# Last FFN down-projection: one wide matmul over the high and low halves of g for the latent segment, with the two partial sums added on the vector engine

A Trainium2 kernel in raw Bass, reviewed for correctness before it was run.

## The reference

~~~python
import math
import jax
import jax.numpy as jnp
from jax import lax
import numpy as np
D_MODEL = 1024
BATCH = 1
SEQ = 256
DEPTH = 2
GRID_W = 64
CTX_LEN = 256
N_MOD = 9
SC_WIDTH = 512
SC_KSIZE = 3
ML_HEADS = 4
ML_DQK = 128
ML_DV = 256
ML_CHUNK = 64
ML_QK_W = ML_HEADS * ML_DQK
ML_V_W = ML_HEADS * ML_DV
DA_HEADS = 4
DA_HALF = 64
DA_DV = 2 * DA_HALF
DA_QK_W = DA_HEADS * 2 * DA_HALF
DA_V_W = DA_HEADS * DA_DV
Q_BLOCK = 128
ROPE_BASE = 10000.0
FFN_HIDDEN = 2816
ALPHA = (2 * DEPTH) ** 0.25
BETA = (8 * DEPTH) ** -0.25
LN_EPS = 1e-5
kernel_name = 'hybrid_conv_mlstm_diffattn_prefix_block'
def mixer_split_sizes():
    return (SC_WIDTH, SC_WIDTH, SC_WIDTH,
            ML_QK_W, ML_QK_W, ML_V_W, ML_V_W, 4 * ML_HEADS,
            DA_QK_W, DA_QK_W, DA_V_W,
            D_MODEL, D_MODEL, D_MODEL)
def split_cols(z):
    idx = np.cumsum(mixer_split_sizes())[:-1].tolist()
    return jnp.split(z, idx, axis=-1)
def layer_norm(x, g, b):
    xf = x.astype(jnp.float32)
    mu = jnp.mean(xf, axis=-1, keepdims=True)
    var = jnp.mean(jnp.square(xf - mu), axis=-1, keepdims=True)
    return ((xf - mu) * lax.rsqrt(var + LN_EPS) * g + b).astype(x.dtype)
def rms_norm(x, g):
    xf = x.astype(jnp.float32)
    return (xf * lax.rsqrt(jnp.mean(jnp.square(xf), axis=-1, keepdims=True) + LN_EPS) * g).astype(x.dtype)
def post_norm(h, delta, g, b):
    return layer_norm(ALPHA * h + delta, g, b)
def modulate(h, shift, scale):
    return h * (1.0 + scale) + shift
def swiglu(u, w_up, w_down):
    a, v = jnp.split(u @ w_up, 2, axis=-1)
    return (jax.nn.silu(a) * v) @ w_down
def centred_depthwise_conv(z, w):
    k, ch = w.shape
    return lax.conv_general_dilated(z, w[:, None, :].astype(z.dtype), window_strides=(1,),
                                    padding=[(k // 2, k // 2)],
                                    dimension_numbers=('NWC', 'WIO', 'NWC'),
                                    feature_group_count=ch)
def axial_rope_tables(row_ids, col_ids, rot_dim):
    n_freq = rot_dim // 4
    inv = ROPE_BASE ** (-jnp.arange(n_freq, dtype=jnp.float32) / n_freq)
    ang = jnp.concatenate([row_ids[:, None] * inv, col_ids[:, None] * inv], axis=-1)
    return jnp.cos(ang), jnp.sin(ang)
def apply_rope(x, cos, sin):
    x1, x2 = jnp.split(x.astype(jnp.float32), 2, axis=-1)
    return jnp.concatenate([x1 * cos - x2 * sin, x1 * sin + x2 * cos], axis=-1).astype(x.dtype)
def to_heads(a, n_heads):
    b, t, _ = a.shape
    return a.reshape(b, t, n_heads, -1).transpose(0, 2, 1, 3)
def from_heads(a):
    b, h, t, d = a.shape
    return a.transpose(0, 2, 1, 3).reshape(b, t, h * d)
def flip_t(a):
    return jnp.flip(a, axis=2)
def mlstm_chunk_scan(q, k, v, log_i, log_f, state):
    b, h, t, _ = q.shape
    dv = v.shape[-1]
    n_chunks = t // ML_CHUNK
    def chunks(a):
        return jnp.moveaxis(a.reshape(b, h, n_chunks, ML_CHUNK, *a.shape[3:]), 2, 0)
    lower = jnp.tril(jnp.ones((ML_CHUNK, ML_CHUNK), dtype=bool))
    def step(carry, xs):
        C, n, m = carry
        qc, kc, vc, ic, fc = xs
        bcum = jnp.cumsum(fc, axis=-1)
        d_log = jnp.where(lower, bcum[..., :, None] - bcum[..., None, :] + ic[..., None, :], -jnp.inf)
        m_inter = bcum + m[..., None]
        m_t = jnp.maximum(m_inter, jnp.max(d_log, axis=-1))
        w_inter = jnp.exp(m_inter - m_t)
        s = jnp.einsum('bhtd,bhsd->bhts', qc, kc).astype(jnp.float32) * jnp.exp(d_log - m_t[..., None])
        num = w_inter[..., None] * jnp.einsum('bhtd,bhde->bhte', qc, C) + jnp.einsum('bhts,bhse->bhte', s, vc)
        den = w_inter * jnp.einsum('bhtd,bhd->bht', qc, n) + jnp.sum(s, axis=-1)
        h_out = num / jnp.maximum(jnp.abs(den), jnp.exp(-m_t))[..., None]
        b_end = bcum[..., -1]
        g_log = b_end[..., None] - bcum + ic
        m_new = jnp.maximum(b_end + m, jnp.max(g_log, axis=-1))
        a_prev = jnp.exp(b_end + m - m_new)
        kw = kc * jnp.exp(g_log - m_new[..., None])[..., None]
        C_new = a_prev[..., None, None] * C + jnp.einsum('bhsd,bhse->bhde', kw, vc)
        n_new = a_prev[..., None] * n + jnp.sum(kw, axis=2)
        return (C_new, n_new, m_new), h_out
    state, hs = lax.scan(step, state, (chunks(q), chunks(k), chunks(v), chunks(log_i), chunks(log_f)))
    return jnp.moveaxis(hs, 0, 2).reshape(b, h, t, dv), state
def mlstm_inputs(mq, mk, mv, mg):
    b, t, _ = mg.shape
    g = mg.astype(jnp.float32).reshape(b, t, 4, ML_HEADS).transpose(2, 0, 3, 1)
    gates = (g[0], g[1], jax.nn.log_sigmoid(g[2]), jax.nn.log_sigmoid(g[3]))
    return (to_heads(mq, ML_HEADS), to_heads(mk, ML_HEADS) * (ML_DQK ** -0.5), to_heads(mv, ML_HEADS), gates)
def bidir_mlstm(q, k, v, gates, state_fwd, state_bwd):
    i_f, i_b, lf_f, lf_b = gates
    h_f, st_f = mlstm_chunk_scan(q, k, v, i_f, lf_f, state_fwd)
    h_b, st_b = mlstm_chunk_scan(flip_t(q), flip_t(k), flip_t(v), flip_t(i_b), flip_t(lf_b), state_bwd)
    return h_f + flip_t(h_b), st_f, st_b
def da_heads(a):
    b, t, _ = a.shape
    return a.reshape(b, t, DA_HEADS, 2, DA_HALF).transpose(0, 2, 3, 1, 4)
def diff_attend(q, k, v, lam):
    s = jnp.einsum('bhjqd,bhjkd->bhjqk', q, k).astype(jnp.float32) * (DA_HALF ** -0.5)
    p = jax.nn.softmax(s, axis=-1)
    w = p[:, :, 0] - lam * p[:, :, 1]
    return jnp.einsum('bhqk,bhkd->bhqd', w.astype(v.dtype), v)
def diff_head_out(o, g, lam_init):
    return from_heads(rms_norm(o, g) * (1.0 - lam_init))
def token_mixer(u, uc, cos, sin, w_in, b_in, conv_w, w_sc, w_ml, w_da, w_o, lam, lam_init, da_g, need_ctx):
    (sb, scg, sx, mq, mk, mv, mo, mg, dq, dk, dv, gs, gm, gd) = split_cols(u @ w_in + b_in)
    (sbc, scc, sxc, mqc, mkc, mvc, moc, mgc, dqc, dkc, dvc, gsc, gmc, gdc) = split_cols(uc @ w_in + b_in)
    y_sc = sb * centred_depthwise_conv(scg * sx, conv_w)
    ql, kl, vl, gl = mlstm_inputs(mq, mk, mv, mg)
    qcm, kcm, vcm, gcm = mlstm_inputs(mqc, mkc, mvc, mgc)
    bsz = ql.shape[0]
    zero = (jnp.zeros((bsz, ML_HEADS, ML_DQK, ML_DV), jnp.float32),
            jnp.zeros((bsz, ML_HEADS, ML_DQK), jnp.float32),
            jnp.zeros((bsz, ML_HEADS), jnp.float32))
    hc_ml, st_f, st_b = bidir_mlstm(qcm, kcm, vcm, gcm, zero, zero)
    hl_ml, _, _ = bidir_mlstm(ql, kl, vl, gl, st_f, st_b)
    y_ml = jax.nn.sigmoid(mo) * from_heads(hl_ml).astype(mo.dtype)
    q_l = apply_rope(da_heads(dq), cos, sin)
    k_l = apply_rope(da_heads(dk), cos, sin)
    v_l = to_heads(dv, DA_HEADS)
    k_c = da_heads(dkc)
    v_c = to_heads(dvc, DA_HEADS)
    k_all = jnp.concatenate([k_l, k_c], axis=3)
    v_all = jnp.concatenate([v_l, v_c], axis=2)
    _, nh, _, t, dh = q_l.shape
    nb = t // Q_BLOCK
    q_blocks = q_l.reshape(bsz, nh, 2, nb, Q_BLOCK, dh).transpose(3, 0, 1, 2, 4, 5)
    o_blocks = lax.map(lambda qb: diff_attend(qb, k_all, v_all, lam), q_blocks)
    o_l = o_blocks.transpose(1, 2, 0, 3, 4).reshape(bsz, nh, t, DA_DV)
    y_da = diff_head_out(o_l, da_g, lam_init)
    y = (jax.nn.sigmoid(gs) * (y_sc @ w_sc) + jax.nn.sigmoid(gm) * (y_ml @ w_ml)
         + jax.nn.sigmoid(gd) * (y_da @ w_da)) @ w_o
    if not need_ctx:
        return y, None
    yc_sc = sbc * centred_depthwise_conv(scc * sxc, conv_w)
    yc_ml = jax.nn.sigmoid(moc) * from_heads(hc_ml).astype(moc.dtype)
    yc_da = diff_head_out(diff_attend(da_heads(dqc), k_c, v_c, lam), da_g, lam_init)
    yc = (jax.nn.sigmoid(gsc) * (yc_sc @ w_sc) + jax.nn.sigmoid(gmc) * (yc_ml @ w_ml)
          + jax.nn.sigmoid(gdc) * (yc_da @ w_da)) @ w_o
    return y, yc
def setup_inputs(seed: int = 0) -> dict:
    key = jax.random.key(seed)
    ks = iter(jax.random.split(key, 32))
    def nrm(shape, s):
        return jax.random.normal(next(ks), shape, jnp.float32) * s
    n_in = sum(mixer_split_sizes())
    f_off = 3 * SC_WIDTH + 2 * ML_QK_W + 2 * ML_V_W + 2 * ML_HEADS
    forget_bias = jnp.tile(jnp.linspace(3.0, 6.0, ML_HEADS, dtype=jnp.float32), 2)
    return {
        'x': nrm((BATCH, SEQ, D_MODEL), 1.0),
        'c': nrm((BATCH, D_MODEL), 1.0),
        'ctx': nrm((BATCH, CTX_LEN, D_MODEL), 1.0),
        'c_ctx': nrm((D_MODEL,), 1.0),
        'w_ada': nrm((DEPTH, D_MODEL, N_MOD * D_MODEL), 0.5 * D_MODEL ** -0.5),
        'b_ada': nrm((DEPTH, N_MOD * D_MODEL), 0.02),
        'ln_g': 1.0 + nrm((DEPTH, 3, D_MODEL), 0.02),
        'ln_b': nrm((DEPTH, 3, D_MODEL), 0.02),
        'ffn1_up': nrm((DEPTH, D_MODEL, 2 * FFN_HIDDEN), D_MODEL ** -0.5),
        'ffn1_down': nrm((DEPTH, FFN_HIDDEN, D_MODEL), BETA * FFN_HIDDEN ** -0.5),
        'ffn2_up': nrm((DEPTH, D_MODEL, 2 * FFN_HIDDEN), D_MODEL ** -0.5),
        'ffn2_down': nrm((DEPTH, FFN_HIDDEN, D_MODEL), BETA * FFN_HIDDEN ** -0.5),
        'w_in': nrm((DEPTH, D_MODEL, n_in), D_MODEL ** -0.5),
        'b_in': nrm((DEPTH, n_in), 0.02).at[:, f_off:f_off + 2 * ML_HEADS].add(forget_bias),
        'conv_w': nrm((DEPTH, SC_KSIZE, SC_WIDTH), SC_KSIZE ** -0.5),
        'w_sc': nrm((DEPTH, SC_WIDTH, D_MODEL), BETA * SC_WIDTH ** -0.5),
        'w_ml': nrm((DEPTH, ML_V_W, D_MODEL), BETA * ML_V_W ** -0.5),
        'w_da': nrm((DEPTH, DA_V_W, D_MODEL), BETA * DA_V_W ** -0.5),
        'w_o': nrm((DEPTH, D_MODEL, D_MODEL), BETA * D_MODEL ** -0.5),
        'lam_q1': nrm((DEPTH, DA_HALF), 0.1),
        'lam_k1': nrm((DEPTH, DA_HALF), 0.1),
        'lam_q2': nrm((DEPTH, DA_HALF), 0.1),
        'lam_k2': nrm((DEPTH, DA_HALF), 0.1),
        'da_norm_g': 1.0 + nrm((DEPTH, DA_DV), 0.02),
    }
def reference(x, c, ctx, c_ctx, w_ada, b_ada, ln_g, ln_b, ffn1_up, ffn1_down, ffn2_up, ffn2_down,
              w_in, b_in, conv_w, w_sc, w_ml, w_da, w_o, lam_q1, lam_k1, lam_q2, lam_k2, da_norm_g):
    n_tok = x.shape[1]
    ROWS = n_tok // GRID_W
    row_ids = jnp.repeat(jnp.arange(ROWS, dtype=jnp.float32), GRID_W)
    col_ids = jnp.tile(jnp.arange(GRID_W, dtype=jnp.float32), ROWS)
    cos, sin = axial_rope_tables(row_ids, col_ids, DA_HALF)
    h, hc = x, ctx
    for l in range(DEPTH):
        last = l == DEPTH - 1
        mods = jnp.split((jax.nn.silu(c) @ w_ada[l] + b_ada[l])[:, None, :], N_MOD, axis=-1)
        mods_c = jnp.split(jax.nn.silu(c_ctx) @ w_ada[l] + b_ada[l], N_MOD, axis=-1)
        h = post_norm(h, 0.5 * mods[2] * swiglu(modulate(h, mods[0], mods[1]), ffn1_up[l], ffn1_down[l]),
                      ln_g[l, 0], ln_b[l, 0])
        hc = post_norm(hc, 0.5 * mods_c[2] * swiglu(modulate(hc, mods_c[0], mods_c[1]), ffn1_up[l], ffn1_down[l]),
                       ln_g[l, 0], ln_b[l, 0])
        lam_init = 0.8 - 0.6 * math.exp(-0.3 * l)
        lam = (jnp.exp(jnp.sum(lam_q1[l].astype(jnp.float32) * lam_k1[l].astype(jnp.float32)))
               - jnp.exp(jnp.sum(lam_q2[l].astype(jnp.float32) * lam_k2[l].astype(jnp.float32))) + lam_init)
        y, yc = token_mixer(modulate(h, mods[3], mods[4]), modulate(hc, mods_c[3], mods_c[4]), cos, sin,
                            w_in[l], b_in[l], conv_w[l], w_sc[l], w_ml[l], w_da[l], w_o[l],
                            lam, lam_init, da_norm_g[l], not last)
        h = post_norm(h, mods[5] * y, ln_g[l, 1], ln_b[l, 1])
        h = post_norm(h, 0.5 * mods[8] * swiglu(modulate(h, mods[6], mods[7]), ffn2_up[l], ffn2_down[l]),
                      ln_g[l, 2], ln_b[l, 2])
        if not last:
            hc = post_norm(hc, mods_c[5] * yc, ln_g[l, 1], ln_b[l, 1])
            hc = post_norm(hc, 0.5 * mods_c[8] * swiglu(modulate(hc, mods_c[6], mods_c[7]), ffn2_up[l], ffn2_down[l]),
                           ln_g[l, 2], ln_b[l, 2])
    return h
_drawn_inputs = setup_inputs
def setup_inputs(seed=0):
    import zlib
    import numpy as np
    out = dict(_drawn_inputs(seed))
    spreads = {}
    factors = {'lam_q1': 3.371, 'lam_k1': 8.0, 'lam_q2': 8.0, 'lam_k2': 8.0, 'da_norm_g': 45.346}
    for name, (base, spread) in spreads.items():
        noise = np.random.default_rng([zlib.crc32(name.encode()), seed]).standard_normal(out[name].shape)
        drawn = base * np.exp(spread * noise) if base else spread * noise
        out[name] = jnp.asarray(drawn.astype(out[name].dtype))
    for name, factor in factors.items():
        out[name] = (out[name] * factor).astype(out[name].dtype)
    return out
~~~

## The kernel before

This version passed the check below.

Parts that the change does not touch are left out, as marked.

~~~python
import math
import numpy as np
import concourse.bass as bass
from concourse import mybir
F32 = mybir.dt.float32
F32R = mybir.dt.float32r
ACT = mybir.ActivationFunctionType
ALU = mybir.AluOpType
AXX = mybir.AxisListType.X
P = 128
D = 1024
KD = D // P
SEG = 256
TOK = 2 * SEG
TT = TOK // P
DEPTH = 2
FH = 2816
KF = FH // P
N_IN = 9232
MG_COL = 4608
GRID_W = 64
HEADS = 4
DQK = 128
DA_HALF = 64
ALPHA = (2 * DEPTH) ** 0.25
EPS = 1e-5
N_MOD = 9
MODT = N_MOD * KD
DOWN_K = [range(0, 6), range(6, 12), range(12, 17), range(17, 22)]
LAST_K = [range(0, 6), range(6, 12), range(12, 18), range(18, 22)]
RAW = 2
RAW_LATE = 4
SPLIT = 4
CH_UP, CH_DOWN, CH_PROJ, CH_WO = 2 * KF, 4 * KD, 48, KD
BLOCK = 4 * P
FOLDS = 8
ADA_BLOCKS = N_MOD * D // BLOCK
SEC = {"sb": 0, "cg": 4, "sx": 8, "mq": 12, "mk": 16, "mv": 20, "mo": 28,
       "dq": 36, "dk": 40, "dv": 44, "gs": 48, "gm": 56, "gd": 64}
ADA_OF = {(0, "up0"): 4, (0, "down0"): 13, (0, "up1"): 16, (1, "up0"): 25, (1, "down0"): 34}
UP_BODIES, DOWN_BODIES = KF // 2, KD // 2
ADA_UP = UP_BODIES - 2
ADA_BEGIN = {(0, "up0"): 1, (0, "up1"): 2, (1, "up0"): 2}
ADA_DOWN = {0: 3, 1: 2}
PEELED = 4
ADA_STEP = {0: 0, 1: 1, 2: 2, 4: 3}
assert ADA_OF[1, "up0"] + ADA_UP == ADA_OF[1, "down0"] == DEPTH * ADA_BLOCKS - ADA_DOWN[1]
NORMS = 3 * DEPTH
LAG = (0, 0, 2, 4)
STAGE_SPLITS = [(b, j) for b in range(4) for j in range(4 if b < 2 else 3)]
STATS_AFTER, SPREAD_AFTER = 2, 4
CENTRED_WO = (3, 4, 0, 1, 2, 5, 6, 7)
POOL_TILES = (4, 5, 6)
DEFERRED = 5
WIDE = SEG + 2
ITEM = [[0], [1], [2, 3], [4, 5], [6, 7]]
ITEM_OF = [0, 1, 2, 2, 3, 3, 4, 4]
CTX, LAT = (0, slice(0, SEG)), (1, slice(SEG, TOK))
def is_wo(n):
    return n % 3 == 2
def seg_order(n):
    if n >= 5:
        return [LAT]
    return [LAT, CTX] if n == 4 else [CTX, LAT]
def pivot_tiles(n):
    return 3 if is_wo(n) else 6
def full_tiles(n):
    return 4 if is_wo(n) else 6
def branch_index(n, k, order):
    full = full_tiles(n)
    return k if k < full else full + order * (KD - full) + k - full
def branches(n):
    return branch_index(n, KD - 1, len(seg_order(n)) - 1) + 1
def centre_index(n, k):
    return CENTRED_WO.index(k) if is_wo(n) else k
def before(n, count, first=1):
    return sum(count(m) for m in range(first, n))
def halves_done(n):
    return before(n + 1, lambda m: (4 if is_wo(m) else 8) * (len(seg_order(m)) - 1))
# ... lines 80 to 93 left out
def xn_count(n, order, k):
    return items_before(n, 1) + len(ITEM) * order + ITEM_OF[k] + 1
def in_col(tile):
    return tile * P + (16 if tile >= 36 else 0)
def bias_at(layer, tile):
    if layer == 0:
        return 2, tile
    return (2, 72 + tile) if tile < 36 else (3, tile - 36)
GATES_BEHIND = (0, 4, 5, 8)
def proj_order(layer):
# ... lines 104 to 134 left out
ORDERS = [proj_order(layer) for layer in range(DEPTH)]
ROPES = [step[1] for step in ORDERS[0] if step[0] == "rope"]
EVAC_ENGINE = {"mq": "act", "mk": "dve", "mv": "dve", "cg": "act", "sx": "dve", "sb": "dve",
               "mo": "act", "dv": "dve", "dq": "act", "dk": "act"}
VALUES = {"mv": 0, "dv": 2}
X_ONLY = {"cg", "sx", "sb", "mq", "mo", "dq"}
# ... lines 141 to 176 left out
GATE_ORDERS = [gate_order(layer) for layer in range(DEPTH)]
GATE_KN = {"gs": KD, "gm": KD, "gd": KD, "sc": 4, "ml": 8, "da": 4}
GATE_CHUNKS = [[step for step in order if step[0] in GATE_KN] for order in GATE_ORDERS]
# ... lines 180 to 182 left out
PLANS, PROJ_R, PROJ_A, PROJ_D = zip(*(proj_plan(order) for order in ORDERS))
NTH_PROJ = {v[1]: k for k, v in PLANS[0].items()}
FIRST_ML = sum(step[0] in EVAC_ENGINE for step in ORDERS[0][:ORDERS[0].index(("ml_s", 0, 0))])
BESIDE_ML = range(FIRST_ML - 3, FIRST_ML + 5 * HEADS)
assert [NTH_PROJ[n] for n in (FIRST_ML - 5, FIRST_ML - 4)] == [("mv", 6), ("mv", 7)] and FIRST_ML % 4 == 3
FIRST_AFTER = (0, 1, 3, 5)
X_FIRST = ORDERS[0][4:ORDERS[0].index(("mk", 0))]
PROJ_BANK = [n % (2 if n in BESIDE_ML else 4) for n in range(CH_PROJ)]
assert all(n % 4 == v[1] % 4 for n, v in NTH_PROJ.items() if v[0] in VALUES)
SCORE_ML = (6, 7, 2, 3)
NUMERATOR = ((6, 7), (2, 3))
# ... lines 194 to 204 left out
BASES, CHUNKS = bases()
def last_chunks(n):
    return BASES[(n - 1) // 3, "down0" if n % 3 == 1 else "down1"][0] + 4 * KD - 4
APART = {last_chunks(n) + q: (n, q) for n in range(1, NORMS) if not is_wo(n) for q in range(4)}
LATE = BASES[DEPTH - 1, "gate"][0]
assert LATE % RAW == 0
FIRST_SLOT = {2: RAW_LATE, 3: RAW_LATE + 1}
def raw_place(base, c, i=0, step=0):
# ... lines 213 to 220 left out
    before = LATE // RAW - 1 if slot < RAW else 0
    return (slot, 16 * (before + (r - LATE) // RAW_LATE + 1) + 16 * step // RAW_LATE * i,
            r - RAW_LATE + 1 + step * i)
def segments(s, n, t0):
# ... lines 225 to 233 left out
KEYS = {("f", 0): [0], ("f", 1): [0, 1], ("f", 2): [0, 1, 2], ("f", 3): [0, 1, 2, 3],
        ("b", 0): [0, 1], ("b", 1): [1], ("b", 2): [0, 1, 2, 3], ("b", 3): [0, 1, 3]}
def build(nc, x, c, ctx, c_ctx, w_ada, b_ada, ln_g, ln_b, ffn1_up, ffn1_down, ffn2_up, ffn2_down,
# ... lines 237 to 253 left out
    fold_out = nc.dram_tensor("fold_out", (P, 2 * BLOCK), F32)
# ... lines 255 to 258 left out
    raw = at("raw", [P, RAW, D], F32)
    w_hi = at("w_hi", [P, SPLIT, D], F32R)
    w_lo = at("w_lo", [P, SPLIT, D], F32R)
    con = at("con", [P, 1032], F32)
    ident, mask_f, mask_b = con[:, 0:128], con[:, 128:256], con[:, 256:384]
    mean_w = con[:, 384:512]
    rope_cos, rope_sin = con[:, 512:768], con[:, 768:1024]
    cols = at("cols", [P, 4, P], F32)
    mods = at("mods", [P, DEPTH * MODT, 2], F32)
    cs = at("cs", [P, KD, 2], F32)
    ada_acc1 = at("ada_acc1", [P, BLOCK], F32)
    ada_row = ada_acc1[0:16, :]
    ada_total = at("ada_total", [P, 4, 2], F32)
    mod_a = at("mod_a", [P, KD, 2], F32)
    mod_b = at("mod_b", [P, KD, 2], F32)
    res_g = at("res_g", [P, KD], F32)
    res_b = at("res_b", [P, KD], F32)
    gate = at("gate", [P, KD, 2], F32)
    neg_lam = at("neg_lam", [P, DEPTH], F32)
    lam_e = at("lam_e", [P, DEPTH, 2], F32)
    gate_bias = at("gate_bias", [P, DEPTH], F32)
    small = at("small", [P, 16], F32)
    wg_in = at("wg_in", [P, KD, 16], F32)
    att = at("att", [P, 2, 10], F32)
    stat = at("stat", [P, 2, 8], F32)
    up_col = at("up_col", [P, 4, 2], F32)
    region = spot[0] = (spot[0] + P - 1) // (2 * P) * (2 * P) + P
    spot[0] += 96 * 1024
    scr = [at(f"scr{i}", [P, TOK], F32) for i in range(6)]
    assert spot[0] <= 229368, spot[0]
    KB = 1024
    ada_in_up = at("ada_in_up", [P, 2, 2 * BLOCK], F32, region + 88 * KB)
    ada_in_down = at("ada_in_down", [P, 2, 2 * BLOCK], F32, region + 96 * KB)
    g_hi = at("g_hi", [P, KF, TOK], F32R, region)
    g_lo = at("g_lo", [P, KF, TOK], F32R, region + KF * TOK * 4)
    x_in = at("x_in", [P, TT, D], F32, region)
    u_first = at("u_first", [P, KD, TOK], F32, region)
    rows = at("rows", [P, 4, P], F32, region + 16 * KB)
    stage = at("stage", [P, 16, D], F32, region + 24 * KB)
    stage_hi = at("stage_hi", [P, 4, D], F32R, u_at)
    stage_lo = at("stage_lo", [P, 4, D], F32R, u_at + KD * TOK * 4)
    cs_parts = at("cs_parts", [P, KD, 28], F32R, region + 18 * KB)
    cs_whole = at("cs_whole", [P, KD, 28], F32, region + 19 * KB)
    lam_in = at("lam_in", [P, DEPTH, 4, DA_HALF], F32, region + 20 * KB)
    lam_p = at("lam_p", [P, DEPTH, 2, DA_HALF], F32, region + 22 * KB)
    y_out = at("y_out", [P, 2, D], F32, region)
    scaled_h = at("scaled_h", [P, KD, SEG], F32, u_at)
    gain_row = at("gain_row", [P, D], F32, region + 88 * KB)
    shift_row = at("shift_row", [P, D], F32, region + 92 * KB)
    head_rows = at("head_rows", [P, HEADS], F32R)
    ysc_hi = at("ysc_hi", [P, 4, TOK], F32R, region)
    ysc_lo = at("ysc_lo", [P, 4, TOK], F32R, region + 8 * KB)
    yml_hi = at("yml_hi", [P, 8, TOK], F32R, region + 16 * KB)
    yml_lo = at("yml_lo", [P, 8, TOK], F32R, region + 32 * KB)
    vaug = at("vaug", [P, TT, HEADS, 257], F32, region + 16 * KB)
    neg_g = at("neg_g", [P, TOK], F32R, region + 32 * KB + KB // 2)
# ... lines 315 to 348 left out
    def y_number(layer, kind, i):
        return 12 * layer + i + (4 if kind == "mo" else 0)
    def raw_tiles(slot, kt_n=KD):
        if slot < RAW:
            return raw[:, slot, :].rearrange("p (k n) -> p k n", n=P)[:, 0:kt_n, :]
        if slot >= RAW_LATE:
            return ada_in_up[:, slot - RAW_LATE, :].rearrange("p (k n) -> p k n", n=P)[:, 0:kt_n, :]
        return h[:, 0:kt_n, (slot - RAW) * P:(slot - RAW + 1) * P]
    def is_apart(r):
        return isinstance(r, int) and r in APART
    def apart_rows(r):
        n, q = APART[r]
        return slice(3 * q - 3, 3 * q - 3 + len(LAST_K[q]) // 2), seg_order(n)[1][1]
    def split_views(r, slot, raw_slot, kn):
        raw_view = raw_tiles(raw_slot, kn)
        if not is_apart(r):
# ... lines 365 to 371 left out
        return hi, lo, raw_view
    def weight_tiles(r, slot, k):
        own = slice(k * P, (k + 1) * P)
        if not is_apart(r):
# ... lines 376 to 380 left out
        return u_hi[:, rows_of.start + k // 2, own], u_lo[:, rows_of.start + k // 2, own]
    def down_kn(c, apart=False):
        return len((LAST_K if apart else DOWN_K)[c % 4])
    def split_room(r):
# ... lines 385 to 389 left out
    ps = [nc.alloc_psum_tensor(f"ps{i}", [P, 512], F32) for i in range(8)]
    mean_of, spread_of = (ps[6], ps[4]), (ps[7], ps[5])
    LAST_DOWN = (4, 5)
    OUT_BANKS = ((2, 3), (4, 1))
    def sem(name):
        return nc.alloc_semaphore(name)
# ... lines 396 to 443 left out
    def wait(eng, s, value):
        if isinstance(value, int) and value <= 0:
            return
        eng.wait_ge(s, value)
    def halves(t0):
        return [(0, slice(0, SEG)), (1, slice(SEG, TOK))] if t0 == 0 else [(1, slice(SEG, TOK))]
    def t0_of(layer, x_only=True):
# ... lines 451 to 468 left out
    def u32_of(n, k):
        return u32(n, ITEM_OF[k])[:, k % 2 * SEG:(k % 2 + 1) * SEG]
    def run(eng, count, body, peel_first=False, peel_last=False):
        n = count - 1 if peel_last else count
        if peel_first:
# ... lines 474 to 476 left out
        if peel_last:
            body(n)
    def run_from_1(eng, count, body, peel_last=False):
        with eng.Fori(1, count - 1 if peel_last else count) as i:
            body(i)
        if peel_last:
            body(count - 1)
    SCORE_BANK, TURN_BANK, OUT_BANK = 4, 6, 7
    TURN_O_BANK = (6, 7, 4, 5)
# ... lines 486 to 502 left out
    SIGMOIDS = ("gs", "gm", "gd")
    def as_rows(a):
        return a.rearrange("(r p) -> r p", p=P)
    VECTOR_ROWS = [(as_rows(c_ctx), 3, 60, 8), (c.rearrange("a (r p) -> (a r) p", p=P), 3, 68, 8)]
# ... lines 507 to 515 left out
    def _(sp):
# ... lines 517 to 521 left out
        for a, tile, r0, n in VECTOR_ROWS[1::2]:
            sp.dma_start(rows[r0:r0 + n, tile, :], a).then_inc(rows_in, 16)
        ada_v = w_ada.rearrange("l (k p) n -> l p k n", p=P)
        for b in range(4):
# ... lines 526 to 528 left out
        def load(place, src, kt_n):
            slot, _, split_before = place
            wait(sp, lo_done, split_before)
            sp.dma_start(raw_tiles(slot, kt_n), src).then_inc(raw_in[slot], 16)
        def ada_load(stage2, block, j, layer, first_column):
            wait(sp, ada_mul, 16 * (block - 4) + 4 * j - 4)
# ... lines 535 to 547 left out
        def up(layer, f):
# ... lines 549 to 552 left out
            def body(i):
# ... lines 554 to 559 left out
                for q in range(4):
                    load(raw_place(base, q, i, 4), columns(src, q // 2 * P + q % 2 * FH, 2 * i * P), KD)
                    if has and early:
                        if q == RAW - 1:
                            sp.wait_ge(lo_done, 4)
                            for j in range(4):
                                ada_load(ada_in_up, block, j, ada_layer, ada_column)
# ... lines 567 to 592 left out
        def down(layer, f):
# ... lines 594 to 597 left out
            def body(i):
                ada = block is not None and isinstance(i, int) and i < ADA_DOWN[layer]
                for q in range(8):
                    ks = (LAST_K if is_apart(base + 8 * i + q) else DOWN_K)[q % 4]
                    load(raw_place(base, q, i, 8), columns(src[:, ks[0]:ks[-1] + 1, :], q // 4 * P, 2 * i * P), len(ks))
                    if ada and q >= 4:
                        if q == 4:
                            sp.wait_ge(g_ready, KF * (2 * layer + f + 1))
                        ada_load(ada_in_down, block + i, q - 4, block // ADA_BLOCKS, BLOCK * (block % ADA_BLOCKS + i))
                    if i == 0 and pending is not None and q in (0, 1):
# ... lines 608 to 612 left out
        def mixer(layer):
            base = BASES[layer, "proj"][0]
            src = w_in[layer].rearrange("(k p) n -> p k n", p=P)
            for step in ORDERS[layer]:
                if step[0] in VALUES:
                    slot, _, split_before = raw_place(base + PLANS[layer][step][0], 0)
                    k, col = step[1] % 4 * 2, in_col(SEC[step[0]] + step[1] // 4 * 4)
                    sp.wait_ge(lo_done, split_before)
                    sp.dma_start(raw[:, slot, :].rearrange("p (k n) -> p k n", k=2), src[:, k:k + 2, col:col + BLOCK]
                                 ).then_inc(raw_in[slot], 16)
                elif step[0] in EVAC_ENGINE:
                    r = base + PLANS[layer][step][0]
# ... lines 625 to 634 left out
            if base == LATE:
                sp.wait_ge(lo_done, LATE)
                sp.wait_ge(h_ready, KD * 5)
            for n, (kind, k) in enumerate(GATE_CHUNKS[layer]):
# ... lines 639 to 663 left out
    def _(pe):
        pe.wait_ge(ident_in, 16)
        def turn_rows():
            pe.wait_ge(rows_in, 16 * 12)
            for n, r in enumerate((120, 120, 108, 78)):
                pe.transpose(ps[4 + n][:, 0:r], rows[0:r, n, :], ident[0:r, 0:r]).then_inc(rows_turned, 1)
        def turn_x(tiles):
# ... lines 671 to 685 left out
        for b in range(4):
            for j in range(4):
# ... lines 688 to 692 left out
                for e in range(2):
                    k, own = 2 * j + e, slice(e * BLOCK, (e + 1) * BLOCK)
                    if n is None:
                        m = pe.matmul(ps[4][0:16, :], window(cs_whole, k, b), stage[:, 4 * b + j, own], start=False,
                                      stop=(b == 3 and k == KD - 1))
                    else:
                        pe.matmul(ps[4][0:16, :], window(cs_parts, k, b), stage_hi[:, n % 4, own], start=(n + e == 0),
                                  stop=False)
                        m = pe.matmul(ps[4][0:16, :], window(cs_parts, k, b), stage_lo[:, n % 4, own], start=False, stop=False)
                if n is not None:
                    m.then_inc(stage_used, 1)
        m.then_inc(ada_summed, 1)
        pe.wait_ge(ada_copied, 1)
        for t in range(4):
            m = pe.matmul(ps[5][:, 8 * t:8 * t + 8], ada_row[:, t * P:(t + 1) * P], con[0:16, 1024:1032],
                          start=True, stop=True)
        m.then_inc(ada_done, 1)
        def ada_columns(block):
            pe.wait_ge(fold_done, block - 3)
            pe.wait_ge(ada_ev, block)
            pe.transpose(ps[4][:, 0:P], fold[:, 0, :], ident).then_inc(ada_turned, 1)
        def chunk(r, slot, bank, parts, cols_of, first=True, last=True, ready=None, signal=chunk_used,
                  after_k=None, then=None):
            pe.wait_ge(lo_done, r + 1)
            for n, (a_hi, a_lo) in enumerate(parts):
                wh, wl = weight_tiles(r, slot, n)
                a, b = first and n == 0, last and n == len(parts) - 1
                if ready is not None:
                    pe.wait_ge(ready[0], ready[1] + n)
                pe.matmul(ps[bank][:, cols_of], wh, a_hi, start=a, stop=False)
                pe.matmul(ps[bank][:, cols_of], wh, a_lo, start=False, stop=False)
                m = pe.matmul(ps[bank][:, cols_of], wl, a_hi, start=False, stop=b)
                if n == len(parts) - 1:
                    m.then_inc(signal, 1)
                if n == after_k:
                    then()
        def of(hi, lo, ks, cols_of):
            return [(hi[:, k, cols_of], lo[:, k, cols_of]) for k in ks]
        def pivot(n):
            pe.wait_ge(sum_done, sums_before(n) + pivot_tiles(n))
            t = slice(norm_t0(n), TOK)
            pe.matmul(ps[6][:, t], mean_w, scr[5][:, t], start=True, stop=True).then_inc(ln_pivot, 1)
        def halves_of(seg):
            return [slice(seg.start + t * P, seg.start + (t + 1) * P) for t in range(2)]
        def statistics(n, order):
            _, seg = seg_order(n)[order]
            one = mean_w[:, 0:1]
            pe.wait_ge(ln_rest, segs_before(n) + order + 1)
            for t, tok in enumerate(halves_of(seg)):
                pe.matmul(spread_of[order][:, t:t + 1], scr[5][:, tok], one, start=True, stop=True)
            pe.wait_ge(ln_added, added_before(n) + branch_index(n, KD - 1, order))
            for t, tok in enumerate(halves_of(seg)):
                m = pe.matmul(spread_of[order][:, 2 + t:3 + t], scr[2][:, tok], one, start=True, stop=True)
            m.then_inc(ln_cols, 1)
            pe.matmul(mean_of[order][:, seg], mean_w, scr[5][:, seg], start=True, stop=True).then_inc(ln_mean, 1)
        def turn_out(tiles):
            for k in tiles:
                pe.wait_ge(h_scaled, k + 1)
                for t in range(2):
                    m = pe.transpose(ps[OUT_BANKS[t][k // 4]][:, k % 4 * P:(k % 4 + 1) * P],
                                     scaled_h[:, k, t * P:(t + 1) * P], ident)
                if k % 4 == 3:
                    m.then_inc(out_turned, 1)
        def last_statistics(n):
            one = mean_w[:, 0:1]
            pe.wait_ge(ln_rest, segs_before(n) + 1)
            for t, tok in enumerate(halves_of(LAT[1])):
                pe.matmul(spread_of[0][:, t:t + 1], scr[5][:, tok], one, start=True, stop=True)
            pe.wait_ge(ln_added, added_before(n) + branch_index(n, KD - 1, 0))
            for t, tok in enumerate(halves_of(LAT[1])):
                m = pe.matmul(spread_of[0][:, 2 + t:3 + t], scr[2][:, tok], one, start=True, stop=True)
            m.then_inc(ln_cols, 1)
        def spread(n, order):
            _, seg = seg_order(n)[order]
            pe.wait_ge(ln_inverse, segs_before(n) + order + 1)
            for t, tok in enumerate(halves_of(seg)):
                m = pe.matmul(spread_of[order][:, tok], stat[:, order, 6 + t:7 + t].to_broadcast([P, P]), ident,
                              start=True, stop=True)
            m.then_inc(ln_spread, 1)
        def interleaved(base, n):
            if n == DEFERRED:
                pe.wait_ge(extra_ready, 1)
            orders = seg_order(n)[0:1] if n == 4 else seg_order(n)
            items = [(order, seg, k) for order, (_, seg) in enumerate(orders) for k in range(KD)]
            for step in range(len(items) + LAG[3]):
                for q in range(4):
# ... lines 779 to 782 left out
                    if nth == 0:
                        pe.wait_ge(lo_done, base + q + 1)
                        if n and is_wo(n):
                            pe.wait_ge(evac_dve, branch_done(n, 4 + q, len(orders) - 1))
                    if q == 0:
                        pe.wait_ge(u_ready, u_count(n, order, k))
                    wh, wl = (w[:, (base + q) % SPLIT, k * P:(k + 1) * P] for w in (w_hi, w_lo))
                    own = slice(0, WIDE) if n == DEFERRED else seg
                    pe.matmul(ps[q][:, own], wh, u_hi[:, k, own], start=(k == 0), stop=False)
                    pe.matmul(ps[q][:, own], wh, u_lo[:, k, own], start=False, stop=False)
                    m = pe.matmul(ps[q][:, own], wl, u_hi[:, k, own], start=False, stop=(k == KD - 1))
                    if nth == len(items) - 1:
                        m.then_inc(chunk_used, 1)
# ... lines 796 to 805 left out
        def up(layer, f, n):
            base, a0, d0 = BASES[layer, f"up{f}"]
            t = slice(t0_of(layer) if f else 0, TOK)
            block = ADA_OF.get((layer, f"up{f}"))
            begin = ADA_BEGIN.get((layer, f"up{f}"))
            if n == 0:
                pe.wait_ge(evac_act, a0)
                pe.wait_ge(evac_dve, d0)
            interleaved(base, n)
            def deferred(i):
                for q in range(4):
                    pe.wait_ge(up_moved, 4 * i + q - 3)
                    chunk(base + q + 4 * i, (base + q) % SPLIT, q, of(u_hi, u_lo, range(KD), slice(0, WIDE)),
                          slice(0, WIDE))
            if n == DEFERRED:
# ... lines 821 to 825 left out
            def body(i):
                for q in range(4):
                    pe.wait_ge(evac_act if q % 2 == 0 else evac_dve, (a0 if q % 2 == 0 else d0) - 1 + 2 * i + q // 2)
                    chunk(base + q + 4 * i, (base + q) % SPLIT, q, of(u_hi, u_lo, range(KD), t), t)
                    if q == 3 and block is not None and (not isinstance(i, int) or begin <= i < begin + ADA_UP):
                        ada_columns(block - begin + i)
            if n == 0:
                pe.wait_ge(const_rest, 16)
            body(1)
            body(2)
            with pe.Fori(3, UP_BODIES - 1) as i:
                body(i)
            body(UP_BODIES - 1)
        def down(layer, f):
            base, a0, d0 = BASES[layer, f"down{f}"]
            t = slice(t0_of(layer) if f else 0, TOK)
            n = 3 * layer + 2 * f + 1
            if n == DEFERRED + 1:
                pe.wait_ge(up_moved, CH_UP - 2)
            else:
                pe.wait_ge(evac_act, a0 - 1)
                pe.wait_ge(evac_dve, d0 - 1)
            block = ADA_OF.get((layer, f"down{f}"))
            def part(q, i, cols_of, signal=chunk_used, bank=None, after_k=None, then=None):
                r = base + q + 8 * i
                ks = (LAST_K if is_apart(r) else DOWN_K)[q % 4]
                chunk(r, (base + q) % SPLIT, q // 4 if bank is None else bank, of(g_hi, g_lo, ks, cols_of), cols_of,
                      first=(q % 4 == 0), last=(q % 4 == 3), signal=signal, after_k=after_k, then=then)
            def body(i):
                for q in range(8):
                    if isinstance(i, int) and i == 0 and q < 4:
                        pe.wait_ge(g_ready, KF * (2 * layer + f) + DOWN_K[q][-1] + 1)
                    if q % 4 == 0:
                        pe.wait_ge(evac_dve, d0 - 1 + 2 * i + q // 4)
                    part(q, i, t)
                    if q == 1 and block is not None and isinstance(i, int) and 0 < i <= ADA_DOWN[layer]:
                        ada_columns(block + i - 1)
            body(0)
            body(1)
            body(2)
            i = DOWN_BODIES - 1
            segs = seg_order(n)
            pe.wait_ge(evac_dve, d0 - 1 + 2 * i)
            if len(segs) == 2:
                for q in range(8):
                    if q == 4:
                        pe.wait_ge(evac_dve, d0 - 1 + 2 * i + 1)
                    part(q, i, segs[0][1], half_done)
                    if q == 0:
                        pivot(n)
                    if q == 1 and block is not None and i <= ADA_DOWN[layer]:
                        ada_columns(block + i - 1)
                if block is not None:
                    pe.wait_ge(ada_ev, block + ADA_DOWN[layer])
                part(0, i, segs[1][1], bank=LAST_DOWN[0], after_k=4, then=lambda: statistics(n, 0))
                part(1, i, segs[1][1], bank=LAST_DOWN[0], after_k=3, then=lambda: spread(n, 0))
                for q in range(2, 8):
                    part(q, i, segs[1][1], bank=LAST_DOWN[q // 4])
            else:
                for q in range(4):
# ... lines 886 to 889 left out
                for q in range(4, 8):
                    part(q, i, segs[0][1], bank=LAST_DOWN[1])
                turn_out(range(0, 6))
                last_statistics(n)
                turn_out(range(6, KD))
        def proj(layer, step):
# ... lines 896 to 898 left out
            if n >= 4:
                earlier = [m for m in range(n) if PROJ_BANK[m] == PROJ_BANK[n]]
                pe.wait_ge(*proj_done(layer, earlier[-1]))
                if n > BESIDE_ML[-1]:
                    pe.wait_ge(hsum_ready, nth_out(layer, HEADS - 1, TT - 1) + 1)
                chunk(base + r, (base + r) % SPLIT, PROJ_BANK[n], of(u_hi, u_lo, range(KD), t), t)
            elif n == 3:
                interleaved(base, 3 * layer + 1)
            if n == 3 + len(X_FIRST):
                pe.wait_ge(u_ready, u_count(3 * layer + 1, 1, KD - 1))
        def values(layer, step):
            kind, i = step
            r, n, _, _ = PLANS[layer][step]
            base, part = BASES[layer, "proj"][0], i % 4
            slot = (base + r) % SPLIT
            pe.wait_ge(lo_done, base + r + 1)
            if part == 0 and kind == "dv":
                pe.wait_ge(hsum_ready, nth_out(layer, HEADS - 1, TT - 1) + 1)
# ... lines 917 to 1089 left out
    def _(act):
# ... lines 1091 to 1095 left out
        def silu_table():
            act.activation(small[:, 15:16], small[:, 0:1], ACT.Silu)
        def split(r, slot, place, kn=KD):
            wait(act, chunk_used, split_room(r))
            raw_slot, landed, _ = place
# ... lines 1101 to 1108 left out
        for a, tile, r0, n in VECTOR_ROWS[0::2]:
            act.dma_start(rows[r0:r0 + n, tile, :], a).then_inc(rows_in, 16)
        def place_x(tiles):
            for d in tiles:
# ... lines 1113 to 1627 left out
    def _(dve):
# ... lines 1629 to 1637 left out
        def after(value):
            dve.wait_ge(dve_chain, value)
        def split(r, slot, place, kn=KD):
            dve.wait_ge(hi_done, r + 1)
            wait(dve, chunk_used, split_room(r))
            hi, lo, whole = split_views(r, slot, place[0], kn)
            dve.tensor_tensor(lo, whole, hi.bitcast(F32), ALU.subtract).then_inc(lo_done, 1)
        def ahead(base, c, i=0, step=0, kn=KD):
            r = base + c + SPLIT
# ... lines 1647 to 1666 left out
        for n, r in enumerate((120, 120, 108, 78)):
            dve.wait_ge(rows_turned, n + 1)
            dve.tensor_copy(cols[:, n, 0:r], ps[4 + n][:, 0:r]).then_inc(cols_ready, 1)
        def ada_place(block, layer, total):
            first = 4 * block - layer * MODT
            m0 = 4 * block
            if isinstance(block, int):
                bias, dst = cols[:, layer, first:first + 4], mods[:, m0:m0 + 4, :]
            else:
                bias, dst = cols[:, layer, bass.ds(first, 4)], mods[:, bass.ds(m0, 4), :]
            dve.tensor_tensor(dst, total, bias.unsqueeze(2).to_broadcast([P, 4, 2]), ALU.add).then_inc(ada_ev, 1)
        def ada_add(block, layer):
            dve.wait_ge(ada_turned, block - 3)
# ... lines 1680 to 1783 left out
        def add_rest(n, k, order):
# ... lines 1785 to 1792 left out
            else:
                link(m)
        def late_branch(n, k, bank, order):
            dve.wait_ge(ln_cent, KD * (n - 1) + centre_index(n, k) + 1)
            segs = seg_order(n)
            for s, seg in (segs if k < full_tiles(n) else segs[order:order + 1]):
                m = dve.scalar_tensor_tensor(h[:, k, seg], ps[bank][:, seg], gate[:, k, s:s + 1], h[:, k, seg],
                                             ALU.mult, ALU.add)
            m.then_inc(evac_dve, 1)
# ... lines 1802 to 1830 left out
            scaled(n, order, 0)
            scaled(n, order, 1)
            low_half(n, order, 0)
            after(taken[1])
            scaled(n, order, 2)
            if splits_of is not None:
                ahead(splits_of, 0)
            low_half(n, order, 1)
            if splits_of is not None:
                ahead(splits_of, 1)
            scaled(n, order, 3)
            low_half(n, order, 2)
            scaled(n, order, 4)
            if splits_of is not None:
                ahead(splits_of, 2)
                ahead(splits_of, 3)
            low_half(n, order, 3)
            low_half(n, order, 4)
        def gate_columns(layer, i, factor):
            m0 = gate_mods(layer, i)
            dve.wait_ge(h_ready, KD * (3 * layer + i + 1))
            dve.tensor_scalar(gate[:, :, :], mods[:, m0:m0 + KD, :], factor, None, ALU.mult)
            link(dve.memset(scr[5][:, :], 0.0))
            columns(3 * layer + i + 1)
        def add_branch(tile, bank, t0, evac, total):
            for s, seg in halves(t0):
                m = dve.scalar_tensor_tensor(h[:, tile, seg], ps[bank][:, seg], gate[:, tile, s:s + 1],
                                             h[:, tile, seg], ALU.mult, ALU.add)
            m.then_inc(evac_dve, 1)
            dve.wait_ge(evac_dve, evac)
            wait(dve, sum_done, total)
            dve.tensor_tensor(scr[5][:, t0:TOK], scr[5][:, t0:TOK], h[:, tile, t0:TOK], ALU.add).then_inc(sum_done, 1)
        def gate_weights(layer):
            dve.wait_ge(wg_cleared, 2 * (layer + 1))
            dve.wait_ge(wg_landed, 16 * (layer + 1))
            hi, lo = (w[:, :, :].rearrange("p k (q n) -> p k q n", q=4)[:, :, :, 0:4] for w in (wg_hi, wg_lo))
            whole = wg_in[:, :, :].rearrange("p k (q n) -> p k q n", q=4)
            link(dve.tensor_copy(hi, whole))
            dve.tensor_tensor(lo, whole, hi.bitcast(F32), ALU.subtract).then_inc(wg_ready, 1)
        def up(layer, f):
            base, a0, d0 = BASES[layer, f"up{f}"]
            g0 = KF * (2 * layer + f)
            t0 = t0_of(layer) if f else 0
            block = ADA_OF.get((layer, f"up{f}"))
            begin = ADA_BEGIN.get((layer, f"up{f}"))
            def body(i):
                has, inner = block is not None, not isinstance(i, int)
                mac = has and (inner or begin - 1 <= i < begin - 1 + ADA_UP)
                add = has and (inner or begin <= i < begin + ADA_UP)
                mac = mac and (inner or i >= 1)
# ... lines 1881 to 1933 left out
            if n == DEFERRED:
# ... lines 1935 to 1939 left out
                deferred(UP_BODIES - 1)
                deferred_low(KF - 2, 0)
                deferred_product(KF - 1, 1)
                deferred_low(KF - 1, 1)
                return
            body(0)
# ... lines 1946 to 1957 left out
            if j == 0:
                wait(dve, acc_stored, 16 * (block - 4))
            for e in es:
                for s in range(2):
                    w, by = stage2[:, j % 2, e * BLOCK:(e + 1) * BLOCK], cs[:, 2 * j + e, s:s + 1]
                    if j == 0 and e == 0:
                        dve.tensor_scalar(ada_acc[:, s, :], w, by, None, ALU.mult).then_inc(ada_mul, 1)
                    else:
                        dve.wait_ge(ada_mul, n + 2 * e + s - 1)
                        dve.scalar_tensor_tensor(ada_acc[:, s, :], w, by, ada_acc[:, s, :], ALU.mult, ALU.add
                                                 ).then_inc(ada_mul, 1)
        def down(layer, f):
            base, _, d0 = BASES[layer, f"down{f}"]
            t0 = t0_of(layer) if f else 0
            n = 3 * layer + 2 * f + 1
            s0 = sums_before(n)
            gate_columns(layer, 2 * f, 0.5)
            block = ADA_OF.get((layer, f"down{f}"))
            def body(i):
                ada = block is not None and i < ADA_DOWN[layer]
                for q in range(8):
                    if q % 4 == 3:
                        e = q // 4
                        dve.wait_ge(chunk_used, base + q + 1 + 8 * i)
                        add_branch(2 * i + e, e, t0, d0 + e + 1 + 2 * i, s0 + e + 2 * i)
                    ahead(base, q, i, 8, down_kn(q))
                    if q == 2 and block is not None and 0 < i <= ADA_DOWN[layer]:
                        ada_add(block + i - 1, block // ADA_BLOCKS)
                    if ada and q in ADA_STEP:
                        ada_products(ada_in_down, block + i, ADA_STEP[q])
            body(0)
            body(1)
            body(2)
            i = DOWN_BODIES - 1
            two = len(seg_order(n)) == 2
            ahead(base, 0, i, 8, down_kn(0, two))
            centre(n, (0, 1, 2, 3))
            ahead(base, 1, i, 8, down_kn(1, two))
            centre(n, (4, 5, 6, 7))
            add_squares(n, (1, 2))
            ahead(base, 2, i, 8, down_kn(2, two))
            if block is not None and i <= ADA_DOWN[layer]:
                ada_add(block + i - 1, block // ADA_BLOCKS)
            add_squares(n, (3, 4))
            ahead(base, 3, i, 8, down_kn(3, two))
            add_squares(n, (5,))
            if two:
                dve.wait_ge(half_done, halves_done(n) - 4)
                late_branch(n, 6, 0, 0)
# ... lines 2007 to 2079 left out
        def proj(layer, step):
# ... lines 2081 to 2089 left out
            if kind == "mk":
                dve.wait_ge(chunk_used, base + r + 1)
                dve.tensor_scalar(kt[:, i, :], bank[:, :], bias, DQK ** -0.5, ALU.add, ALU.mult).then_inc(evac_dve, 1)
            elif kind == "sx":
                dve.wait_ge(chunk_used, base + r + 1)
# ... lines 2095 to 2462 left out
def constants():
# ... lines 2464 to 2474 left out
    out[:, 512:768] = np.tile(np.cos(ang), (4, 1))
    out[:, 768:1024] = np.where(row % 64 < 32, -1.0, 1.0) * np.tile(np.sin(ang), (4, 1))
    out[0:16, 1024:1032] = np.kron(np.eye(4), np.tile(np.eye(2), (2, 1)))
    return out
_INS = ["x", "c", "ctx", "c_ctx", "w_ada", "b_ada", "ln_g", "ln_b", "ffn1_up", "ffn1_down", "ffn2_up",
        "ffn2_down", "w_in", "b_in", "conv_w", "w_sc", "w_ml", "w_da", "w_o", "lam_q1", "lam_k1", "lam_q2",
        "lam_k2", "da_norm_g"]
def kernel(**inputs):
# ... lines 2483 to 2486 left out
    for name in _INS + ["consts"]:
        a = constants() if name == "consts" else np.ascontiguousarray(inputs[name])
        arrays[f"in_{name}"] = a
        args.append(nc.dram_tensor(f"in_{name}", a.shape, mybir.dt.from_np(a.dtype), kind="ExternalInput").ap())
    args.append(nc.dram_tensor("out_0", (1, SEG, D), F32, kind="ExternalOutput").ap())
# ... lines 2492 to 2495 left out
~~~

## The change

In the second down-projection of the last layer only the 256 latent columns are live, so each PSUM bank was half used and every weight tile took three 256-column matmuls. The change views `g_hi` and `g_lo` as one tensor `g` and streams both halves past the high weights in a single 512-column matmul. The low-weight product is added to the first half of the bank. `add_branch` then folds both halves of the bank into `h`, and `PAIRED` limits this to the first three bodies of norm 6.

~~~diff
--- before.py
+++ after.py
@@ -51,8 +51,9 @@
 STATS_AFTER, SPREAD_AFTER = 2, 4
 CENTRED_WO = (3, 4, 0, 1, 2, 5, 6, 7)
 POOL_TILES = (4, 5, 6)
 DEFERRED = 5
+PAIRED = {6: range(0, 3)}
 WIDE = SEG + 2
 ITEM = [[0], [1], [2, 3], [4, 5], [6, 7]]
 ITEM_OF = [0, 1, 2, 2, 3, 3, 4, 4]
 CTX, LAT = (0, slice(0, SEG)), (1, slice(SEG, TOK))
@@ -286,8 +287,9 @@
     spot[0] += 96 * 1024
     scr = [at(f"scr{i}", [P, TOK], F32) for i in range(6)]
     assert spot[0] <= 229368, spot[0]
     KB = 1024
+    g = at("g", [P, 2, KF, TOK], F32R, region)
     ada_in_up = at("ada_in_up", [P, 2, 2 * BLOCK], F32, region + 88 * KB)
     ada_in_down = at("ada_in_down", [P, 2, 2 * BLOCK], F32, region + 96 * KB)
     g_hi = at("g_hi", [P, KF, TOK], F32R, region)
     g_lo = at("g_lo", [P, KF, TOK], F32R, region + KF * TOK * 4)
@@ -725,8 +727,17 @@
                 if n == len(parts) - 1:
                     m.then_inc(signal, 1)
                 if n == after_k:
                     then()
+        def paired_chunk(r, slot, bank, ks, first, last):
+            pe.wait_ge(lo_done, r + 1)
+            for n, k in enumerate(ks):
+                wh, wl = weight_tiles(r, slot, n)
+                pe.matmul(ps[bank][:, :].rearrange("p (s t) -> p s t", s=2), wh, g[:, :, k, SEG:TOK],
+                          start=(first and n == 0), stop=False)
+                m = pe.matmul(ps[bank][:, 0:SEG], wl, g[:, 0, k, SEG:TOK], start=False,
+                              stop=(last and n == len(ks) - 1))
+            m.then_inc(chunk_used, 1)
         def of(hi, lo, ks, cols_of):
             return [(hi[:, k, cols_of], lo[:, k, cols_of]) for k in ks]
         def pivot(n):
             pe.wait_ge(sum_done, sums_before(n) + pivot_tiles(n))
@@ -848,8 +859,11 @@
             block = ADA_OF.get((layer, f"down{f}"))
             def part(q, i, cols_of, signal=chunk_used, bank=None, after_k=None, then=None):
                 r = base + q + 8 * i
                 ks = (LAST_K if is_apart(r) else DOWN_K)[q % 4]
+                if i in PAIRED.get(n, ()):
+                    paired_chunk(r, (base + q) % SPLIT, q // 4, ks, q % 4 == 0, q % 4 == 3)
+                    return
                 chunk(r, (base + q) % SPLIT, q // 4 if bank is None else bank, of(g_hi, g_lo, ks, cols_of), cols_of,
                       first=(q % 4 == 0), last=(q % 4 == 3), signal=signal, after_k=after_k, then=then)
             def body(i):
                 for q in range(8):
@@ -1851,10 +1865,14 @@
             dve.wait_ge(h_ready, KD * (3 * layer + i + 1))
             dve.tensor_scalar(gate[:, :, :], mods[:, m0:m0 + KD, :], factor, None, ALU.mult)
             link(dve.memset(scr[5][:, :], 0.0))
             columns(3 * layer + i + 1)
-        def add_branch(tile, bank, t0, evac, total):
-            for s, seg in halves(t0):
+        def add_branch(tile, bank, t0, evac, total, paired=False):
+            if paired:
+                own = h[:, tile, SEG:TOK]
+                link(dve.scalar_tensor_tensor(own, ps[bank][:, SEG:TOK], gate[:, tile, 1:2], own, ALU.mult, ALU.add))
+                m = dve.scalar_tensor_tensor(own, ps[bank][:, 0:SEG], gate[:, tile, 1:2], own, ALU.mult, ALU.add)
+            for s, seg in () if paired else halves(t0):
                 m = dve.scalar_tensor_tensor(h[:, tile, seg], ps[bank][:, seg], gate[:, tile, s:s + 1],
                                              h[:, tile, seg], ALU.mult, ALU.add)
             m.then_inc(evac_dve, 1)
             dve.wait_ge(evac_dve, evac)
@@ -1978,9 +1996,9 @@
                 for q in range(8):
                     if q % 4 == 3:
                         e = q // 4
                         dve.wait_ge(chunk_used, base + q + 1 + 8 * i)
-                        add_branch(2 * i + e, e, t0, d0 + e + 1 + 2 * i, s0 + e + 2 * i)
+                        add_branch(2 * i + e, e, t0, d0 + e + 1 + 2 * i, s0 + e + 2 * i, i in PAIRED.get(n, ()))
                     ahead(base, q, i, 8, down_kn(q))
                     if q == 2 and block is not None and 0 < i <= ADA_DOWN[layer]:
                         ada_add(block + i - 1, block // ADA_BLOCKS)
                     if ada and q in ADA_STEP:
~~~

## The check

The check is the build for the chip, then a run in the instruction-level simulator with its race detector on. The run must end, and the outputs must be finite and agree with the reference within bounds. The ways it can end:

A. it passes
B. a data race: two accesses to the same memory (SBUF, PSUM or DRAM) that nothing orders, a PSUM bank conflict among them
C. a semaphore race: a wait that different increments can meet, or an increment or clear that is not ordered with a wait and can change what the wait sees
D. deadlock or hang: instructions wait on each other for ever, whether the build finds the cycle, the simulator stops, or the run times out
E. NaN or inf turns up in an output or on the way
F. wrong values: finite, but they differ from the reference by more than the check allows
G. a read of memory that was never written or still holds another tile's data, or an access out of bounds
H. the build refuses the kernel: no space, an operand or instruction that the hardware rules do not allow, or a check of the builder such as low-precision accumulation
I. the chip stops the program with an error

## The review, before the run

**Layout of `g`.** `g` is `[P, 2, KF, TOK]` F32R at `region`. `g[:, 0]` starts at `region` and `g[:, 1]` at `region + KF*TOK*4`, which are the addresses of `g_hi` and `g_lo`. It ends at 2·22·512·4 = 90112 bytes, or 88 KB, exactly where `ada_in_up` begins. The slice `g[:, :, k, SEG:TOK]` is two runs of 256 elements with a step of 11264, which fits a 16-bit step. These are the columns that the old `t` selected for the last layer.

**Arithmetic.** Columns 0:256 collect wh·g_hi + wl·g_hi, and columns 256:512 collect wh·g_lo. These are the same three products as before. `gate[:, tile, 1:2]` is the gate that `halves(SEG)` chose. Only the rounding order changes.

**Written bits.** The matmul with `start` covers all 512 columns of the bank, so both halves are overwritten once. Chunks q = 1..3 (and 5..7) have `first=False` and accumulate. The narrow `wl` matmul comes after the wide one and never carries `start`. `stop` falls only on columns 0:256. The Trainium skill's PSUM page says `last_mm` has no observable effect on the hardware. A simulator that tracks open groups by column could still object.

**Columns 0:256 of banks 0 and 1 are newly used.**
- The deferred up-projection used columns 0:258 of banks 0..3. `pe.wait_ge(up_moved, CH_UP - 2)` waits for 42 moves, which leaves only chunks 42 and 43, in banks 2 and 3.
- Between bodies, the wait on `evac_dve` at `d0 - 1 + 2 * i + q // 4` precedes the next `start`. That semaphore rises only after the second of the two paired reads.
- `turn_out` later writes bank 1 from column 0. The visible PE wait before body 3, d0+5, covers only tile 4. `pivot(n)` waits for six sums, and sum six follows tile 5's evacuation. Its call for the single-segment case is in omitted lines, but the old read of bank 1 already needed the same bank-level order.

**Semaphore counts.** `paired_chunk` raises `chunk_used` once per chunk on its last matmul, as `chunk` did. `add_branch` still raises `evac_dve` once and `sum_done` once. Weight splitting and loads therefore see the same totals.

**Vector read-after-write.** Both updates write `own`. The first is wrapped in `link`, and `gate_weights` shows that `link` waits: it reads `hi` straight after `link(dve.tensor_copy(hi, whole))`. The extra link sits in a Python-unrolled body. The visible `after(taken[1])` appears to use a recorded count rather than a fixed total, but `link` itself is not shown.

**Readiness of g.** `body` still waits on `g_ready` before q = 0..3 of body 0, before `part` is called. The old chunk read both halves under the same wait. The wide read skips over rows still being written, so it needs exact footprints from the race detector. Existing code already depends on this: raw weights land in `h` columns 0:256 while `add_branch` updates columns 256:512.

**Selection.** `n` is 6 only for layer 1, f = 1, on both PE and DVE. Bodies 0, 1 and 2 are Python integers on both sides, and body 3 stays on `chunk` and `late_branch`. `APART` stops at n = 4, so `DOWN_K` and the normal weight slots apply. `weight_tiles` is indexed by position in the chunk, as before, and `g` by absolute `k`.

**Operand rules.** The matmul takes 512 output columns in one bank, with matching `[P, 2, 256]` shapes. The vector instruction has one PSUM tensor input, and all its operands start at partition 0.

**Least trusted.** The least certain place is the wide matmul: a three-dimensional F32R operand read through a tensor name that nothing writes, whose group is stopped on half its columns. A builder check on rounding of F32R producers or a column-wise group check would stop it there. No line shown closes that fully, but nothing indicates such a check either.

Chances: A 77%, B 5%, C 2%, D 2%, E 1%, F 4%, G 2%, H 6%, I 1%.

Forecast: A.

## The result

The version read memory that it had not written, or went out of bounds.

~~~text
RuntimeError: Attempt to read data for sbuf tensor g_83 (id: 40) accessed memory that's potentially conflicting with
  - g_hi_86 (line 246, 
~~~

## The repair

A later version passed the same check. Against the failing version:

~~~diff
--- before.py
+++ after.py
@@ -282,23 +282,22 @@
     wg_in = at("wg_in", [P, KD, 16], F32)
     att = at("att", [P, 2, 10], F32)
     stat = at("stat", [P, 2, 8], F32)
     up_col = at("up_col", [P, 4, 2], F32)
     region = spot[0] = (spot[0] + P - 1) // (2 * P) * (2 * P) + P
     spot[0] += 96 * 1024
     scr = [at(f"scr{i}", [P, TOK], F32) for i in range(6)]
     assert spot[0] <= 229368, spot[0]
     KB = 1024
-    g = at("g", [P, 2, KF, TOK], F32R, region)
     ada_in_up = at("ada_in_up", [P, 2, 2 * BLOCK], F32, region + 88 * KB)
     ada_in_down = at("ada_in_down", [P, 2, 2 * BLOCK], F32, region + 96 * KB)
-    g_hi = at("g_hi", [P, KF, TOK], F32R, region)
-    g_lo = at("g_lo", [P, KF, TOK], F32R, region + KF * TOK * 4)
+    g = at("g", [P, 2, KF, TOK], F32R, region)
+    g_hi, g_lo = g[:, 0], g[:, 1]
     x_in = at("x_in", [P, TT, D], F32, region)
     u_first = at("u_first", [P, KD, TOK], F32, region)
     rows = at("rows", [P, 4, P], F32, region + 16 * KB)
     stage = at("stage", [P, 16, D], F32, region + 24 * KB)
     stage_hi = at("stage_hi", [P, 4, D], F32R, u_at)
     stage_lo = at("stage_lo", [P, 4, D], F32R, u_at + KD * TOK * 4)
     cs_parts = at("cs_parts", [P, KD, 28], F32R, region + 18 * KB)
     cs_whole = at("cs_whole", [P, KD, 28], F32, region + 19 * KB)
     lam_in = at("lam_in", [P, DEPTH, 4, DA_HALF], F32, region + 20 * KB)
~~~

## Why

**The fault.** The change adds another allocation over the bytes that `g_hi` and `g_lo` already cover. `g = at("g", [P, 2, KF, TOK], F32R, region)` starts at `region`. `g_hi = at("g_hi", [P, KF, TOK], F32R, region)` starts there too, and `g_lo` starts at `region + KF * TOK * 4`, which is the address of `g[:, 1]`.

The addresses agree exactly, but to the checker these are three tensors. The change adds no write through the name `g`. The code that produces the values is in omitted lines that the diff does not touch, so it still uses the old names. The only uses of `g` in the change are the two moving operands of `paired_chunk`: `g[:, :, k, SEG:TOK]` and `g[:, 0, k, SEG:TOK]`.

**How the message comes about.** `PAIRED` holds only norm 6, and `n = 3 * layer + 2 * f + 1` gives 6 only for layer 1, f = 1. The earlier down-projections go through `chunk`, which reads `g_hi` and `g_lo` by their own names.

The first read of `g` in PE order is therefore in `body(0)` of that last down-projection. With q = 0, `part` calls `paired_chunk`, and its first wide matmul reads `g` at k = 0. The bytes of its first half then belong to `g_hi`, so the read is refused: `Attempt to read data for sbuf tensor g_83 (id: 40) accessed memory that's potentially conflicting with - g_hi_86`. The suffixes 83 and 86 fit the order of the `at` calls: `g`, `ada_in_up`, `ada_in_down`, `g_hi`.

Overlap alone is not what is refused. The version before the change places `x_in`, `stage`, `vaug`, `ysc_hi`, `g_hi` and others over the same region, and it passed. What is new here is a read under one name of data that was produced under another.

**The repair.** One line removes the fault: `g_hi, g_lo = g[:, 0], g[:, 1]`. The two separate allocations disappear and both names become views of `g`. Producers that write `g_hi` or `g_lo` now write the tensor that `paired_chunk` reads. The views have the same shape, `[P, KF, TOK]`, so `of(g_hi, g_lo, ks, cols_of)` and the other users stay as they were.

Moving the `at("g", ...)` line below the two `ada_in` lines has nothing to do with the cure, as far as the printed call shows, since the address is passed explicitly in both places.

The repair leaves `paired_chunk`, `add_branch`, `PAIRED` and every wait alone, and that version passed. The wide matmul, the group stopped on half its columns, the `link` between the two vector updates and the semaphore counts are therefore all acceptable to this check.

By address arithmetic the repair moves no byte, so it does not change what the instructions compute. It is still more than silencing. Producer and consumer now share one tensor, so the checker can follow the data from the write to the read.

**Not settled.** The printed message is cut off after `g_hi_86`. It does not show whether `g_lo` was listed as well, nor which instruction was refused. That it was the first wide matmul follows from code order. The text also does not say by what rule bytes pass from one name to another.

## On a chip

By the shown evidence only the checker objects. The Trainium skill's SBUF page describes an operand as a start address with steps and counts, with no tensor name in it, and by the code's arithmetic `g` addresses the same bytes as `g_hi` and `g_lo`. The repaired version, with the same addresses and waits, passed the simulator; nothing was run on a chip.

## The review in hindsight

The review put its finger on the place but not on the letter. It named as least trusted "a three-dimensional F32R operand read through a tensor name that nothing writes", then feared only a rounding check in the builder or a column-wise group check. It gave G 2% and forecast A.

What was missing is a step after "Layout of `g`". That paragraph is right that the two halves start at "the addresses of `g_hi` and `g_lo`", but the review did not go on to ask whether the checker tracks bytes by address alone or by tensor. The closing remark, "nothing indicates such a check either", was not tested against a checker that refuses bytes still belonging to another tensor, which is what G describes.

The printed code was enough to raise this. `g` has its own `at(...)` call, the change adds no write through it, and it is read in `paired_chunk`. Elsewhere the code takes a second name for data as a view, as in `ada_row = ada_acc1[0:16, :]` or `hi.bitcast(F32)`. Nothing contradicts the gate, semaphore and written-bits analysis: the repair left those lines alone and passed. The address arithmetic holds too, since the repair keeps the same addresses.

## What to carry to other kernels

When a change adds a second allocation at an existing address, list for that name every write and every read. A name that is read but never written can be refused by a checker that tracks ownership by tensor, however exactly the addresses match. To read two adjacent buffers as one operand, allocate the whole once and make the parts views of it. Overlapping allocations that passed before do not show that a read across names will pass.
